# A change to a kernel

A Trainium2 kernel in raw Bass for eight cores. Each change is traced through the code before it is run; then its result is given, and at the end why.

## The inputs

From the reference program:

~~~python
D_MODEL = 1024
BATCH = 1
SEQ = 512
DEPTH = 1
HEAD_DIM = 128
GDN_HEADS = 4
GDN_QK = GDN_HEADS * HEAD_DIM
GDN_V = GDN_HEADS * HEAD_DIM
GDN_CONV = 4
GDN_CHUNK = 64
NSA_HEADS = 4
NSA_KV_GROUPS = 1
NSA_HPG = NSA_HEADS // NSA_KV_GROUPS
NSA_Q = NSA_HEADS * HEAD_DIM
NSA_KV = NSA_KV_GROUPS * HEAD_DIM
CMP_LEN = 32
CMP_STRIDE = 16
SLC_BLOCK = 64
SLC_TOPK = 16
WINDOW = 512
NSA_Q_BLOCK = 64
FORCE_SCORE = 1.0e4
MEM_LEN = 256
XA_HEADS = 4
XA_HEAD_DIM = D_MODEL // XA_HEADS
D_FF = ((8 * D_MODEL // 3 + 255) // 256) * 256
ROPE_THETA = 10000.0
LN_EPS = 1e-5
RMS_EPS = 1e-6
NEG = -1.0e30
ATTN_SCALE = HEAD_DIM ** -0.5
DN_ALPHA = (2 * DEPTH) ** 0.25
DN_BETA = (8 * DEPTH) ** -0.25
IN_SPLITS = (3 * GDN_QK, GDN_V, GDN_HEADS, GDN_HEADS, NSA_Q, 6 * NSA_KV, 3 * NSA_HEADS, D_MODEL, D_MODEL)
N_IN = sum(IN_SPLITS)
kernel_name = "hybrid_gdn_nsa_deepnorm_block"
~~~

The reference program's inputs, by name, type and shape, before any split over the cores:

~~~text
x: float32 [1, 512, 1024]
mem: float32 [1, 256, 1024]
positions: int32 [1, 512]
w_in: float32 [1, 1024, 5396]
gdn_conv_w: float32 [1, 4, 1536]
gdn_a_log: float32 [1, 4]
gdn_dt_bias: float32 [1, 4]
gdn_norm_w: float32 [1, 128]
cmp_pos_k: float32 [1, 32, 128]
cmp_pos_v: float32 [1, 32, 128]
cmp_k_w1: float32 [1, 4096, 128]
cmp_k_w2: float32 [1, 128, 128]
cmp_v_w1: float32 [1, 4096, 128]
cmp_v_w2: float32 [1, 128, 128]
w_up_gdn: float32 [1, 512, 1024]
w_up_nsa: float32 [1, 512, 1024]
w_mix_out: float32 [1, 1024, 1024]
ln1_g: float32 [1, 1024]
ln1_b: float32 [1, 1024]
xa_wq: float32 [1, 1024, 1024]
xa_wk: float32 [1, 1024, 1024]
xa_wv: float32 [1, 1024, 1024]
xa_wo: float32 [1, 1024, 1024]
ln2_g: float32 [1, 1024]
ln2_b: float32 [1, 1024]
ffn_w_gate: float32 [1, 1024, 2816]
ffn_w_up: float32 [1, 1024, 2816]
ffn_w_down: float32 [1, 2816, 1024]
ln3_g: float32 [1, 1024]
ln3_b: float32 [1, 1024]
~~~

## The kernel

This version passes the check below. Parts that the changes do not touch are left out, as marked.

~~~python
from contextlib import ExitStack
import numpy as np
import concourse.bass as bass
from concourse import mybir
F32 = mybir.dt.float32
F32R = mybir.dt.float32r
I32 = mybir.dt.int32
ALU = mybir.AluOpType
ACT = mybir.ActivationFunctionType
AX_X = mybir.AxisListType.X
NCORES = 8
P = 128
S, D, ML = 512, 1024, 256
T = S // NCORES
OWN = S - T
KD = D // P
R = S // P
H = 4
HD = 128
XH = 4
XD = D // XH
FF = 2816
FH = FF // 2
JF = FH // P
# ... lines 25 to 30 stand in the diff
CMP_LEN, CMP_STRIDE = 32, 16
N_CMP = S // CMP_STRIDE - CMP_LEN // CMP_STRIDE + 1
ALPHA = 2.0 ** 0.25
COL_QG, COL_K, COL_V, COL_Z = 0, H * HD, 2 * H * HD, 3 * H * HD
COL_A = 4 * H * HD
# ... lines 36 to 38 left out
COL_GA = COL_GN + 3 * H
COL_GB = COL_GA + D
C_IDENT, C_UPPER, C_ONES, C_PAIR, C_LEVEL = 0, P, 2 * P, 3 * P, 4 * P
# ... lines 42 to 52 left out
LEVELS = (4, 5, 6)
# ... lines 54 to 59 left out
N_WIN = 14
X_PARTS = (0, 2, 5, 7, 8)
STREAM = [("win", 0), ("win", 1), ("win", 2), ("q", 0), ("win", 3), ("q", 1), ("zn", 0), ("zn", 1), ("win", 4), ("zn", 2),
          ("zn", 3), ("win", 5), ("ga", 0), ("ga", 1), ("ga", 2), ("win", 6), ("ga", 3),
          ("gb", 0), ("gb", 1), ("cmp", 0), ("cmp", 1), ("cmp", 2), ("cmp", 3), ("gb", 2), ("gb", 3)]
STREAM += [(name, i) for name, loads in (("upb", 2), ("upa", 2), ("mix", 4), ("xq", 4), ("xk", 4),
                                         ("xv", 4), ("xo", 4), ("ff", 3 * KD), ("down", JF)) for i in range(loads)]
# ... lines 67 to 74 stand in the diff
    for n, load in enumerate(STREAM):
# ... lines 76 to 82 stand in the diff
    return slot, before, [slot[:n].count(slot[n]) + 1 for n in range(len(STREAM))]
SLOT, BEFORE, TURN = slots_in_order()
class Chain:
    def __init__(self, eng, sem):
        self.eng, self.sem, self.n = eng, sem, 0
    def do(self, ins):
        self.n += 1
        ins.then_inc(self.sem, 1)
    def wait(self):
        self.eng.wait_ge(self.sem, self.n)
# ... lines 93 to 99 stand in the diff
            return ctx.enter_context(nc.semaphore(name))
        KB = 1024
        base = 16512
        def reg(name, shape, at_kb, dt=F32):
            n = 4 * int(np.prod(shape[1:]))
            assert base + int(at_kb * KB) + n <= nc.sbuf_usable_end, (name, at_kb)
            return nc.alloc_sbuf_tensor_at(name, shape, dt, offset=base + int(at_kb * KB))
# ... lines 107 to 112 left out
        RT, AT = 17.25, 65.25
# ... lines 114 to 119 left out
        BT = AT + 48
        kvT = reg("kvT", [P, 2 * H, S], BT)
        nsaT = reg("nsaT", [P, 6, S], BT + 16)
        GT = BT + 28
# ... lines 124 to 128 left out
        XT = GT + 40
# ... lines 130 to 158 left out
        abg_w = reg("abg_w", [P, KD, 32], GT + 8)
        abgT = reg("abgT", [P, S], GT + 20)
        blk = reg("blk", [P, 2, CMP_LEN, 32], XT + 8)
        pn = reg("pn", [P, 4, S], AT + 8)
        pT = reg("pT", [P, 2, R, 2 * P], AT + 16)
# ... lines 164 to 212 stand in the diff
        s_x, s_ax, s_e, s_l, s_eb, g16, beta = (sm(88 + 16 * n, 16) for n in range(7))
        gcgl, egc, egl, etail = sm(200, 32), sm(232, 16), sm(248, 16), sm(264, 16)
        gsig = sm(280, 6)
# ... lines 216 to 222 left out
        ident, upper, ones, pair = const(C_IDENT), const(C_UPPER), const(C_ONES), const(C_PAIR)
# ... lines 224 to 226 left out
        banks = ctx.enter_context(nc.psum_tensor("banks", [P, 8, 512], F32))
        pb = [banks[:, n, :] for n in range(8)]
        x_loaded = [sem(f"x{n}_loaded") for n in range(4)]
        first_loaded = sem("first_loaded")
        slot_loaded = [sem(f"slot{n}_loaded") for n in range(NSLOT)]
        ring_used = sem("ring_used")
        cst_loaded, xown_loaded, mem_loaded, ln_rows, ln_gain, out_stored = (sem(k) for k in (
            "cst_loaded", "xown_loaded", "mem_loaded", "ln_rows", "ln_gain", "out_stored"))
        zeroed = sem("zeroed")
        decay_terms, decay_hi, decay_lo, sq_lo, ones_done = (sem(k) for k in (
            "decay_terms", "decay_hi", "decay_lo", "sq_lo", "ones_done"))
        pos_loaded = sem("pos_loaded")
        own_loaded, own_cut = sem("own_loaded"), sem("own_cut")
        x_hi, x_lo, w_hi, w_lo, win_ps, win_out = (sem(k) for k in ("x_hi", "x_lo", "w_hi", "w_lo", "win_ps", "win_out"))
        act_chain, dve_chain = sem("act_chain"), sem("dve_chain")
        abg_loaded, abg_t, abg_tcopied, abg_ps, abg_copied = (
            sem(k) for k in ("abg_loaded", "abg_t", "abg_tcopied", "abg_ps", "abg_copied"))
        rope_arg, rope_act, rope_done = sem("rope_arg"), sem("rope_act"), sem("rope_done")
        pads_zero, conv_done, kv_silu = sem("pads_zero"), sem("conv_done"), sem("kv_silu")
        sq_done, sq_ps, rln_done, rn_done, l2_done = (sem(k) for k in ("sq_done", "sq_ps", "rln_done", "rn_done", "l2_done"))
# ... lines 247 to 255 stand in the diff
        x_zero, diag_cut, blk_inv = sem("x_zero"), sem("diag_cut"), sem("blk_inv")
# ... lines 257 to 264 stand in the diff
        y_done = sem("y_done")
        turn_ps, turn_done = sem("turn_ps"), sem("turn_done")
        TURN_Y, TURN_N1, TURN_Q, TURN_O, TURN_N2 = 1, 2, 3, 4, 5
# ... lines 268 to 273 stand in the diff
        def head(h, n=P):
            return slice(h * n, (h + 1) * n)
        def chunk(c):
            return slice(c * P, (c + 1) * P)
# ... lines 278 to 299 left out
        def _(sp):
            def load(n):
                name, i = STREAM[n]
                if BEFORE[n] is not None:
                    old, old_i = STREAM[BEFORE[n]]
                    if old == "win":
                        sp.wait_ge(w_lo, 2 * old_i + 2)
                    else:
                        sp.wait_ge(ring_used, used(old, old_i))
                if name == "ff":
                    src = ffn_main[i // 3 * 2 + i % 3] if i % 3 < 2 else ffn_rest[i // 3]
                else:
                    src = ffn_down[i] if name == "down" else stream[n]
                sp.dma_start(slots[SLOT[n]][:, 0:src.shape[-1]], src).then_inc(slot_loaded[SLOT[n]], 16)
            def loads(first, end):
                for n in range(PLACE[first], PLACE[end]):
                    load(n)
            sp.dma_start(slots[0][:, 0:D], stream[0][:, 0:D]).then_inc(first_loaded, 16)
            def x_part(n):
                sp.dma_start(xraw[:, X_PARTS[n]:X_PARTS[n + 1], :], xT[:, X_PARTS[n]:X_PARTS[n + 1], :]).then_inc(x_loaded[n], 16)
            x_part(0)
            sp.dma_start(slots[0][:, D:2 * D], stream[0][:, D:2 * D]).then_inc(slot_loaded[0], 16)
            x_part(1)
            sp.dma_start(abg_w[:, :, :], w_abg).then_inc(abg_loaded, 16)
# ... lines 324 to 326 left out
            sp.dma_start(posi[:, :], pos[0].partition_broadcast(P)).then_inc(pos_loaded, 16)
            sp.dma_start(cst[:, :], table).then_inc(cst_loaded, 16)
            load(2)
            sp.dma_start(w2s[:, :, :], w2).then_inc(own_loaded, 16)
            loads(("q", 0), ("cmp", 1))
# ... lines 332 to 360 stand in the diff
                sp.wait_ge(ln_done, 4 + p + 1)
                sp.dma_start(out[:, part(p)], xn[:, part(p)]).then_inc(out_stored, 16)
            sp.wait_ge(out_stored, 32)
        @block.gpsimd
        def _(pool):
# ... lines 366 to 378 left out
                pool.affine_select(out=decay[:, h, :], in_=decay[:, h, :], compare_op=ALU.is_ge, fill=0.0,
                                   base=0, pattern=[[0, R], [1, P]], channel_multiplier=-1).then_inc(dmask_done, 1)
            w_low(N_WIN - 1)
# ... lines 382 to 388 stand in the diff
                                 odd(A2T.rearrange("p h s -> p (h s)"), l)).then_inc(a2_odd, 1)
# ... lines 390 to 396 stand in the diff
            def ring_wait(name, i):
                n = PLACE[name, i]
                pe.wait_ge(slot_loaded[SLOT[n]], 16 * TURN[n])
                return slots[SLOT[n]]
# ... lines 401 to 408 left out
            def window_step(n, k):
# ... lines 410 to 413 left out
                if k == KD - 1:
                    last.then_inc(win_ps, 1)
# ... lines 416 to 428 left out
            def half_load(bank, lhsT, name, i, first, last_load):
                w = ring_wait(name, i)
                for k in range(2):
                    for hf in range(2):
                        last = mm(pb[bank][head(hf, T), :], lhsT(2 * i + k), w[:, 1024 * k + 512 * hf:1024 * k + 512 * hf + 512],
                                  start=i == first and k == 0, stop=i == last_load and k == 1)
# ... lines 435 to 440 stand in the diff
                        wait_turned(turned, i)
                    half_load(bank, lhsT, name, i, -1 if on_residual else 0, loads - 1)
            def residual(bank, old):
                for hf in range(2):
                    mm(pb[bank][head(hf, T), :], alpha[:, head(hf, T)], old[:, :], start=True, stop=False)
# ... lines 446 to 453 left out
            def own_load(name, i):
                if name == "q":
# ... lines 456 to 459 left out
                    last.then_inc(ring_used, 1)
                else:
                    half_load({"zn": 5, "ga": 6, "gb": 7}[name], own, name, i, 0, 3)
            def key_norm(h):
# ... lines 464 to 472 left out
                mm(pb[2 + h % 2], ones_r[:, :], sq_h[:, h % 2, :], start=False, stop=True).then_inc(sq_ps, 1)
# ... lines 474 to 611 left out
            def turn_branch_values(n):
# ... lines 613 to 615 left out
                last.then_inc(vs_ps, 1)
# ... lines 617 to 622 left out
            pe.wait_ge(win_out, N_WIN)
# ... lines 624 to 636 left out
            pe.wait_ge(vs_done, 1)
            pe.wait_ge(hc4_done, 1)
            mm(pb[6][:, 0:64], hc4[:, :], sel, start=True, stop=True).then_inc(h_ps, 1)
            for h in range(H):
                merge(1, h, h)
            pe.wait_ge(qn_roped, 1)
            pe.wait_ge(win_roped, 2)
            scores(0)
# ... lines 645 to 651 stand in the diff
                    last = turn(pb[h][:, chunk(c)], Xinv[:, h, chunk(c)], ident)
                last.then_inc(y_ps, 1)
            pe.wait_ge(kc_done, 3)
            for g in range(2):
                last = mm(pb[6][:, head(g, 32)], q_rows(g), kcmpT[:, :], start=True, stop=True)
            last.then_inc(cs_ps, 1)
            scores(1)
            for h in range(H):
# ... lines 660 to 663 left out
                last.then_inc(z_ps, 1)
# ... lines 665 to 672 left out
            pe.wait_ge(vs_done, 2)
# ... lines 674 to 684 left out
            def v_intra(c):
                if c >= 2:
                    pe.wait_ge(v_done, 2 * (c - 1))
# ... lines 688 to 698 left out
            v_intra(0).then_inc(v_ps, 1)
            pe.wait_ge(wt_done, H)
            for c in range(R):
                if c:
                    for h in range(H):
                        if h % 2 == 0:
                            pe.wait_ge(st_done, 2 * (c - 1) + h // 2 + 1)
                        last = mm(pb[c % 2][:, head(h)], wTneg[:, h, chunk(c)], state[:, h, :], start=False,
                                  stop=h == H - 1)
                    last.then_inc(v_ps, 1)
# ... lines 709 to 718 left out
                if c < R - 1:
                    for h in range(H):
                        if h % 2 == 0:
                            pe.wait_ge(v_done, 2 * c + h // 2 + 1)
                        last = mm(pb[2][:, head(h)], ktail[:, h, chunk(c)], vnew[:, h, :], start=True, stop=True)
                    last.then_inc(st_ps, 1)
# ... lines 725 to 728 left out
            pe.wait_ge(qdec_done, 1)
            for h in range(H):
                mm(pb[3][:, head(h, T)], state[:, h, :], q_dec[:, h, :], start=h == 0, stop=False)
            pe.wait_ge(v_done, 2 * R)
            for h in range(H):
                last = mm(pb[3][:, head(h, T)], vnew[:, h, :], attn[:, h, :], start=False, stop=h == H - 1)
# ... lines 735 to 747 stand in the diff
                rows = slice(32 * (n - 1), 32 * (n - 1) + KD)
                for j in range(4):
                    for hf in range(2):
                        pick = ident[rows, rows][:, 4 * hf + j:4 * hf + j + 1].to_broadcast([KD, T])
                        last = mm(pb[NORM_BANKS[n - 1][v]][head(hf, T), chunk(j)], pick,
                                  cst[rows, C_NORMS + P * v:C_NORMS + P * (v + 1)], start=True, stop=True)
                last.then_inc(ln_rows, 1)
            def norm_turn(n, stat_bank, bank_pair):
                norm_rows(n, 0)
# ... lines 757 to 768 stand in the diff
                for j in range(4):
                    last = turn(pb[h][:, chunk(j)], qkH[:, h, chunk(j)], ident)
                last.then_inc(qkt_ps, 1)
# ... lines 772 to 781 left out
            def mix_memory(g, ks):
                pe.wait_ge(pt_done, 4 + g + 1)
                for k in ks:
                    for m in range(2):
                        at = (k % 2) * ML + g * P
                        last = mm(pb[k // 2][:, at:at + P], mN[:, m, chunk(k)], pxT[:, m, chunk(g)], start=m == 0, stop=m == 1)
                    if g == 1 and k % 2:
                        last.then_inc(pm_ps, 1)
            for h in range(XH):
                if h < 2:
                    wait_turned(TURN_Q, h)
                half_load(4 + h, lambda k: xqT[:, k % 4, k // 4, :], "xk", h, h, h)
# ... lines 794 to 806 stand in the diff
            mix_memory(1, range(KD))
            for n in range(4):
                w = ring_wait("xv", n)
# ... lines 810 to 818 left out
                last.then_inc(ring_used, 1)
# ... lines 820 to 822 left out
            for k in range(KD):
                x = xnT[:, k % 4, k // 4, :]
                for i in range(3):
                    if 3 * k + i in (0, 2):
                        wait_turned(TURN_N2, (3 * k + i) // 2)
                    w = ring_wait("ff", 3 * k + i)
# ... lines 829 to 838 left out
                    last.then_inc(ring_used, 1)
# ... lines 840 to 857 left out
        def _(act):
# ... lines 859 to 919 left out
            def log_norm(h):
                act.wait_ge(sq_ps, h + 1)
# ... lines 922 to 939 left out
            act.wait_ge(conv_done, 2 * H)
            act.activation(kvT[:, H:2 * H, :], kvT[:, H:2 * H, :], ACT.Silu).then_inc(kv_silu, 1)
            act.wait_ge(l2_done, 1)
            act.wait_ge(ring_used, used("q", 1))
            act.activation(qraw[0:T + GDN_CONV - 1, :], pb[4][0:T + GDN_CONV - 1, :], ACT.Copy).then_inc(own_out, 1)
            act.wait_ge(ring_used, used("zn", 3))
            act.activation(znraw[:, :], pb[5], ACT.Copy).then_inc(own_out, 1)
            tile_out(9)
            for h in range(H):
                act.wait_ge(decay_terms, h + 1)
                act.activation(gh[:, h, :], decay[:, h, :], ACT.Copy).then_inc(decay_hi, 1)
            for h in range(H):
                act.wait_ge(v_tps, h + 1)
                act.activation(vnat[:, h, :], pb[2 + h % 2], ACT.Copy).then_inc(vn_done, 1)
            act.wait_ge(own_turn_ps, 1)
            act.wait_ge(kn_done, 2 * H)
            act.activation(qrT, pb[4].rearrange("p (h t) -> p h t", h=H)[:, :, 0:T + GDN_CONV - 1], ACT.Copy).then_inc(own_turned, 1)
            act.wait_ge(own_turn_ps, 2)
            act.activation(znT, pb[5].rearrange("p (h t) -> p h t", h=H), ACT.Copy).then_inc(own_turned, 1)
            tile_out(10)
            for h in range(H):
# ... lines 961 to 967 stand in the diff
            tile_out(11)
            act.wait_ge(sq_ps, H + 1)
            ch.link(act.activation(qrn[:, :, :], pb[5][:, 0:H * T].rearrange("p (h t) -> p h t", h=H), ACT.Ln,
                                   scale=float(HD), bias=eps_q))
            act.activation(qrn[:, :, :], qrn[:, :, :], ACT.Exp, scale=-0.5).then_inc(qrn_done, 1)
            act.wait_ge(a2_done, H)
            for a in range(2):
                out_piece, in_piece = diag_pieces(a)
                act.activation(out_piece, in_piece, ACT.Copy).then_inc(diag_cut, 1)
# ... lines 977 to 979 left out
            for a in range(2):
                out_piece, in_piece = inverse_pieces(a)
                act.activation(out_piece, in_piece, ACT.Copy).then_inc(blk_inv, 1)
            tile_out(13)
            act.wait_ge(ring_used, used("cmp", 3))
            act.activation(hc4[:, :], pb[4][:, 0:P], ACT.Copy).then_inc(hc4_done, 1)
            act.wait_ge(ring_used, used("ga", 3))
            act.activation(gA[:, :], pb[6], ACT.Sigmoid).then_inc(own_out, 1)
            def odd_turned(n, k, h):
                act.wait_ge(y_ps, H * n + k + 1)
                act.activation(Yodd[:, h, :, :].rearrange("p n i -> p (n i)"), pb[h][:, 0:2 * P], ACT.Copy).then_inc(yi_done, 1)
            for h in range(H):
                odd_turned(0, h, h)
            act.wait_ge(ring_used, used("gb", 3))
            act.activation(gB[:, :], pb[7], ACT.Sigmoid).then_inc(own_out, 1)
            act.activation(zT[:, :, :], znT[:, :, 0:T], ACT.Silu).then_inc(own_turned, 1)
            def branch_values(n):
                act.wait_ge(vs_ps, n + 1)
                act.activation(vn[:, n, :], pb[6 + n], ACT.Copy).then_inc(vs_done, 1)
# ... lines 999 to 1002 left out
            act.wait_ge(h_ps, 1)
            act.activation(hcmpT[:, :], pb[6][:, 0:64], ACT.Silu).then_inc(h_done, 1)
            act.activation(warm, eps_ln, ACT.Exp)
            for h in range(H):
                act.wait_ge(y_ps, 2 * H + h + 1)
                act.activation(Yinv[:, h, :], pb[h], ACT.Copy).then_inc(yi_done, 1)
# ... lines 1009 to 1020 left out
            for h in range(H):
                act.wait_ge(wt_ps, h + 1)
                act.activation(wTneg[:, h, P:S], pb[h][:, P:S], ACT.Copy, scale=-1.0).then_inc(wt_done, 1)
# ... lines 1024 to 1029 left out
            act.activation(pcT[:, :], pb[3][0:32, 0:2 * P], ACT.Copy).then_inc(ct_done, 1)
# ... lines 1031 to 1033 left out
            act.wait_ge(o_ps, 1)
            o3 = pb[3][:, 0:H * T].rearrange("p (h t) -> p h t", h=H)
            act.activation(oT[:, :, :], o3, ACT.Copy).then_inc(osq_done, 1)
# ... lines 1037 to 1043 stand in the diff
                for p in range(2):
# ... lines 1045 to 1051 stand in the diff
                act.activation(gain_rows[:, :], pb[NORM_BANKS[n - 1][0]], ACT.Copy).then_inc(ln_gain, 1)
                act.wait_ge(ln_var, n)
# ... lines 1054 to 1063 stand in the diff
                act.activation(qkH[:, h, :], pb[4 + h], ACT.Copy).then_inc(qk_done, 1)
            def qk_turned(h):
                act.wait_ge(qkt_ps, h + 1)
                act.activation(qk5[:, :, :, h, :], pb[h].rearrange("p (j f t) -> p j f t", j=4, f=2),
                               ACT.Copy).then_inc(qkt_done, 1)
# ... lines 1069 to 1073 left out
            for g in range(2):
# ... lines 1075 to 1078 left out
                act.activation(pxT[:, :, chunk(g)], pb[7][:, 0:ML].rearrange("p (m q) -> p m q", m=2),
                               ACT.Copy).then_inc(pt_done, 1)
            act.wait_ge(ring_used, used("xv", 3))
            for p in range(2):
                act.activation(yH[:, part(p)], pb[7][:, part(p)], ACT.Copy).then_inc(halves_out, 1)
# ... lines 1084 to 1086 left out
            for b in range(3):
                act.wait_ge(ring_used, used("ff", 3 * KD - 3 + b // 2 * 2))
                act.activation(silu_t[:, FA[b]:FA[b] + FB[b]], pb[FF_BANK[0][b]][:, 0:FB[b]], ACT.Silu).then_inc(ff_silu, 1)
            for i in range(3):
                act.wait_ge(ht_ps, i + 1)
                n = min(4, JF - 4 * i)
                act.activation(hT[:, 4 * i:4 * i + n, :, :].rearrange("p j f t -> p (j f t)"), pb[HT_BANK[i]][:, 0:n * P],
                               ACT.Copy).then_inc(ht_done, 1)
            std(3)
        @block.vector
        def _(dve):
# ... lines 1098 to 1129 left out
            def conv(n):
# ... lines 1131 to 1133 left out
                for tap in range(1, GDN_CONV):
                    c = 3 * H * tap + col
                    ins = dve.scalar_tensor_tensor(out=kvT[:, n, :], in0=pads[:, n % 4, 13 + tap:13 + tap + S],
# ... lines 1137 to 1194 left out
            def rope_keys(i):
                dve.wait_ge(win_out, 2 * H + i + 1)
                if i:
                    dve.wait_ge(win_roped, i)
# ... lines 1199 to 1219 left out
            def own_conv():
# ... lines 1221 to 1223 left out
                dve.wait_ge(win_roped, 2)
                ch.link(dve.tensor_tensor(qT[:, :, :], qrT[:, :, 0:T], tap_of(0), ALU.mult))
                for tap in range(1, GDN_CONV):
                    ch.link(dve.tensor_tensor(q_t[:, :, :], qrT[:, :, tap:tap + T], tap_of(tap), ALU.mult))
                    ins = dve.tensor_tensor(qT[:, :, :], qT[:, :, :], q_t[:, :, :], ALU.add)
# ... lines 1229 to 1235 stand in the diff
            def blocks(n):
                dve.wait_ge(win_out, 2 * H + 2 + n + 1)
                for a in range(2):
                    seg = nsaT[:, n, :].rearrange("p (m l) -> p l m", l=CMP_STRIDE)[:, :, a:a + N_CMP]
                    place = vecT[:, nv + 32 * n + 16 * a:nv + 32 * n + 16 * a + 16].unsqueeze(2).to_broadcast([P, 16, N_CMP])
                    dve.tensor_tensor(blk[:, n, 16 * a:16 * a + 16, 0:N_CMP], seg, place, ALU.add).then_inc(blk_done, 1)
# ... lines 1242 to 1260 left out
            def inverse_of_blocks():
# ... lines 1262 to 1265 left out
                dve.wait_ge(qrn_done, 1)
                dve.tensor_tensor(qn[:, :, :], qT[:, :, :], qrn[:, :, :], ALU.mult).then_inc(q_l2, 1)
# ... lines 1268 to 1353 left out
            def spread(n, h):
                dve.wait_ge(z_ps, H * n + H)
                dve.tensor_tensor(Zodd[:, h, :, :, :],
                                  pb[5][:, chunk(h)].rearrange("p (n j) -> p n j", n=2).unsqueeze(2).to_broadcast([P, 2, 2, T]),
                                  level(LEVELS[n]).unsqueeze(1).to_broadcast([P, 2, 2, T]), ALU.mult).then_inc(zi_done, 1)
# ... lines 1359 to 1364 left out
            dve.wait_ge(qdec_done, 1)
# ... lines 1366 to 1370 left out
            dve.tensor_tensor(qnT[:, :, :], qnT[:, :, :], q_t2[:, :, :], ALU.add).then_inc(qn_roped, 1)
# ... lines 1372 to 1374 left out
                x_odd_copy(5, h)
            for h in range(H):
                spread(1, h)
# ... lines 1378 to 1384 stand in the diff
            dve.wait_ge(kc_done, 1)
            rope(kcmpT[:, 0:N_CMP], cosT[:, ends], lambda a, b: sinX[a:b, ends], kcmp_t[:, 0:N_CMP], kc_done)
            dve.wait_ge(cs_ps, 1)
            for g in range(2):
                ch.link(dve.tensor_tensor(pc[:, g, :], pb[6][:, head(g, 32)], cmpadd, ALU.add))
                ch.link(dve.tensor_reduce(nst[:, 12 + g:13 + g], pc[:, g, :], AX_X, ALU.max))
                dve.tensor_scalar(pc[:, g, :], pc[:, g, :], nst[:, 12 + g:13 + g], None, ALU.subtract).then_inc(cs_sub, 1)
            for h in range(H):
                dve.wait_ge(z_ps, 2 * H + h + 1)
# ... lines 1394 to 1404 left out
            for c in range(R):
                dve.wait_ge(v_ps, c + 1)
                if c:
                    dve.wait_ge(st_ps, c)
                for p in range(2):
                    two = slice(2 * p, 2 * p + 2)
                    dve.tensor_tensor(vnew[:, two, :], pb[c % 2][:, part(p)].rearrange("p (h d) -> p h d", h=2),
                                      beta[:, c * H + 2 * p:c * H + 2 * p + 2].unsqueeze(2).to_broadcast([P, 2, HD]),
                                      ALU.mult).then_inc(v_done, 1)
                if c < R - 1:
                    probs(c + 1)
                    dve.wait_ge(st_ps, c + 1)
                    for p in range(2):
                        two = slice(2 * p, 2 * p + 2)
                        ps = pb[2][:, part(p)].rearrange("p (h d) -> p h d", h=2)
                        if c == 0:
                            dve.tensor_copy(state[:, two, :], ps).then_inc(st_done, 1)
                        else:
                            dve.tensor_tensor(state[:, two, :], state_dec[:, two, :], ps, ALU.add).then_inc(st_done, 1)
# ... lines 1424 to 1481 left out
def constant_table(core, vecs, dt_bias, a_log, norms):
# ... lines 1483 to 1493 left out
    half = np.arange(P) % 2
# ... lines 1495 to 1499 left out
    before = S - (core + 1) * T
# ... lines 1501 to 1510 left out
    half = P // 2
# ... lines 1512 to 1518 left out
def weight_stream(w_in, cmp_k_w1, cmp_v_w1, w_up_gdn, w_up_nsa, w_mix_out, xa_wq, xa_wk, xa_wv, xa_wo):
# ... lines 1520 to 1527 left out
    cmp = np.stack([cmp_k_w1, cmp_v_w1]).reshape(2, 2, 16, P, P).transpose(1, 0, 3, 2, 4).reshape(4, P, 2048)
    loads = {"win": window, "q": q, "zn": rows(zn), "ga": rows(w_in[:, COL_GA:COL_GA + D]),
             "gb": rows(w_in[:, COL_GB:COL_GB + D]), "cmp": cmp, "upb": rows(w_up_nsa), "upa": rows(w_up_gdn),
             "mix": rows(w_mix_out), "xq": rows(xa_wq), "xk": rows(xa_wk.T), "xv": rows(xa_wv), "xo": rows(xa_wo)}
    return np.ascontiguousarray(np.stack([loads[name][i] for name, i in STREAM[:N_RING_STREAM]]))
def kernel(x, mem, positions, w_in, gdn_conv_w, gdn_a_log, gdn_dt_bias, gdn_norm_w, cmp_pos_k, cmp_pos_v,
# ... lines 1534 to 1537 left out
    x, mem, positions, w_in = (np.asarray(a) for a in (x, mem, positions, w_in))
    w = w_in[0]
    stream = weight_stream(w, *(np.asarray(a)[0] for a in (cmp_k_w1, cmp_v_w1, w_up_gdn, w_up_nsa, w_mix_out, xa_wq, xa_wk,
                                                           xa_wv, xa_wo)))
    gate, up, down = (np.asarray(a)[0] for a in (ffn_w_gate, ffn_w_up, ffn_w_down))
    halves = [a.reshape(KD, P, 2, FH) for a in (gate, up)]
    wide = np.stack([a[..., 0:1024].reshape(KD, P, 2, 2, 512).transpose(0, 1, 3, 2, 4) for a in halves], axis=1)
    ffn_main = np.ascontiguousarray(wide.reshape(2 * KD, P, 2048))
    ffn_rest = np.ascontiguousarray(np.stack([a[..., 1024:] for a in halves], axis=2).reshape(KD, P, 4 * FB[2]))
    ffn_down = np.ascontiguousarray(down.reshape(2, JF, P, D).transpose(1, 2, 0, 3).reshape(JF, P, 2 * D))
    logits = np.concatenate([w[:, COL_A:COL_A + 2 * H], w[:, COL_GN:COL_GN + 3 * H]], axis=1)
    norms = [np.asarray(a)[0] for a in (ln1_g, ln1_b, ln2_g, ln2_b, ln3_g, ln3_b)]
    shared = {
        "w_abg": np.ascontiguousarray(np.pad(logits, ((0, 0), (0, 12))).reshape(KD, P, 32).transpose(1, 0, 2)),
# ... lines 1552 to 1558 stand in the diff
    in_maps = []
    for core in range(NCORES):
        end = (core + 1) * T
        window = np.zeros((S, D), x.dtype)
        window[S - end:] = x[0, :end]
        places = np.zeros((1, S), positions.dtype)
        places[:, S - end:] = positions[:, :end]
        in_maps.append({
# ... lines 1567 to 1573 stand in the diff
    out = nc.dram_tensor("out", (P, D // 2), F32, kind="ExternalOutput").ap()
    build(nc, *args, out)
    res = run_bass_kernel_spmd(nc, in_maps, core_ids=list(range(NCORES)))
    rows = []
    for core in range(NCORES):
        o = res.results[core]["out"]
        rows.append(np.concatenate([o[:T], o[T:]], axis=1))
    return np.concatenate(rows, axis=0)[None]
~~~

## The check

Each version is built for the chip and then run in the instruction-level simulator with its race detector on. The run must end, and the outputs must be finite and agree with the reference within bounds. A version can fail by a data race, a semaphore race, a deadlock, NaN or inf, wrong values, a read of memory that it has not written, or a refusal by the build. The simulator fills memory that was never written with NaN and refuses most reads of bytes that still belong to an earlier tile. The race detector takes semaphore waits and drains, with what follows from them, as order. Queue order serves between TensorE's matmuls and transposes, except in the row-tile case below; on another engine it does not order a compute instruction's write after an earlier compute instruction's read, whatever the distance. It also counts as data races, when nothing orders them, two engines on one PSUM bank and 32-partition quadrant, reads included; two matmuls from different row tiles of one tiling mode into one bank and quadrant; and two Pool instructions in which different Q7 cores both read or both write the same 16 partitions, the cores being counted from each operand's start partition. A wait on an engine's compute instruction covers its earlier compute instructions. Most reads of SBUF or PSUM bytes last written under another tensor's name are refused, padding included.

## Change 1, to the kernel above

~~~diff
--- before.py
+++ after.py
@@ -25,6 +25,7 @@
 FB, FA = (512, 512, 384), (0, 512, 1024)
 FF_BANK, HT_BANK = ((3, 4, 5), (0, 1, 2)), (6, 0, 1)
 NORM_BANKS = ((2, 3), (4, 5), (2, 3))
+MEMORY_ORDER, MEMORY_BANK = ((0, 0), (1, 0), (0, 1), (1, 1)), (1, 4, 1, 5)
 NEG = -1.0e30
 LN_EPS, RMS_EPS = 1e-5, 1e-6
 GDN_CONV = 4
@@ -67,8 +68,9 @@
 PLACE = {load: n for n, load in enumerate(STREAM)}
 N_RING_STREAM = PLACE["ff", 0]
 NRING = 6
-FRESH = {("cmp", 1): 6, ("upb", 0): 7, ("xq", 0): 8, ("xq", 1): 9, ("xq", 2): 10, ("xq", 3): 11, ("xk", 0): 12, ("xk", 1): 13,
-         ("xk", 2): 14, ("xk", 3): 15, ("xv", 0): 16, ("xv", 1): 17, ("ff", 10): 18, ("ff", 11): 19}
+FRESH = {("cmp", 1): 6, ("upb", 0): 7, ("mix", 0): 8, ("xq", 1): 9, ("xq", 2): 10, ("xq", 3): 11, ("xk", 0): 12, ("xk", 1): 13,
+         ("xk", 2): 14, ("xk", 3): 15, ("xv", 0): 16, ("xv", 1): 17, ("xv", 2): 18, ("xv", 3): 19, ("ff", 11): 20}
+HELD = {("ff", 12): ("upa", 0)}
 NSLOT = NRING + len(FRESH)
 def slots_in_order():
     slot, before, oldest = [], [], 0
@@ -76,7 +78,12 @@
         if n < NRING or load in FRESH:
             slot.append(n if n < NRING else FRESH[load])
             before.append(None)
+        elif load in HELD:
+            slot.append(slot[PLACE[HELD[load]]])
+            before.append(None)
         else:
+            if STREAM[oldest] in HELD.values():
+                oldest += 1
             slot.append(slot[oldest])
             before.append(oldest)
             oldest += 1
@@ -93,7 +100,7 @@
     def link(self, ins):
         self.do(ins)
         self.wait()
-def build(nc, xT, x_own, pos, w_abg, stream, ffn_main, ffn_rest, ffn_down, w2, memT, memN, table, out):
+def build(nc, xT, x_own, pos, w_abg, stream, ffn_main, ffn_rest, ffn_down, w2, memT, table, out):
     ctx = ExitStack()
     with ctx:
         def sem(name):
@@ -164,49 +171,49 @@
         vn = reg("vn", [P, 2, S], AT + 24)
         gA = reg("gA", [P, 512], AT + 28)
         gB = reg("gB", [P, 512], AT + 30)
-        xown = reg("xown", [P, 512], AT + 32)
+        xown = reg("xown", [P, 512], XT + 6)
         qraw = reg("qraw", [P, 512], XT + 16)
         znraw = reg("znraw", [P, 512], XT + 18)
         qrT = ktail[:, :, (R - 1) * P:(R - 1) * P + T + GDN_CONV - 1]
         znT = kdec[:, :, 0:P]
         qT, q_t, qrn, qn = (reg(name, [P, H, T], XT + 20 + n) for n, name in enumerate(("qT", "q_t", "qrn", "qn")))
-        q_dec = reg("q_dec", [P, H, T], AT + 39.25)
-        zT = reg("zT", [P, H, T], AT + 40.25)
-        qnT = reg("qnT", [P, H, T], AT + 41.25)
-        q_t2 = reg("q_t2", [P, H, T], AT + 45.25)
-        attn = reg("attn", [P, H, T], AT + 44.25)
+        q_dec = reg("q_dec", [P, H, T], AT + 35)
+        zT = reg("zT", [P, H, T], AT + 36)
+        qnT = reg("qnT", [P, H, T], XT + 25)
+        q_t2 = reg("q_t2", [P, H, T], AT + 38)
+        attn = reg("attn", [P, H, T], AT + 34)
         expq = reg("expq", [P, H, T], XT + 25)
-        oT = reg("oT", [P, H, T], AT + 46.25)
-        kcmpT = reg("kcmpT", [P, 32], AT + 47.25)
-        kcmp_t = reg("kcmp_t", [P, 32], AT + 47.375)
-        hcmpT = reg("hcmpT", [P, 64], AT + 47.5)
-        hc4 = reg("hc4", [P, P], AT + 34)
-        vcmp = reg("vcmp", [32, HD], AT + 34.5)
-        pc = reg("pc", [P, 2, 32], AT + 35)
-        pcT = reg("pcT", [32, 2 * P], AT + 38)
+        oT = reg("oT", [P, H, T], AT + 37)
+        kcmpT = reg("kcmpT", [P, 32], AT + 33.25)
+        kcmp_t = reg("kcmp_t", [P, 32], AT + 33.375)
+        hcmpT = reg("hcmpT", [P, 64], AT + 33.5)
+        hc4 = reg("hc4", [P, P], AT + 32)
+        vcmp = reg("vcmp", [32, HD], AT + 32.5)
+        pc = reg("pc", [P, 2, 32], AT + 33)
+        pcT = reg("pcT", [32, 2 * P], AT + 39)
         w2s = reg("w2s", [P, 2, HD], XT + 24)
-        o_sq = reg("o_sq", [P, H, T], AT + 36)
-        obT = reg("obT", [P, H, T], AT + 37)
-        gain_rows = reg("gain_rows", [P, 512], AT + 34)
+        o_sq = reg("o_sq", [P, H, T], AT + 39)
+        obT = reg("obT", [P, H, T], AT + 38)
+        gain_rows = reg("gain_rows", [P, 512], XT + 6)
         yH = reg("yH", [P, 512], AT + 24)
         yT = reg("yT", [P, 4, 2, T], AT + 26)
-        xn = reg("xn", [P, 512], AT + 42)
-        xnT = reg("xnT", [P, 4, 2, T], AT + 44)
-        xqH = reg("xqH", [P, 512], AT + 46)
+        xn = reg("xn", [P, 512], AT + 36)
+        xnT = reg("xnT", [P, 4, 2, T], AT + 38)
+        xqH = reg("xqH", [P, 512], XT + 24)
         xqT = reg("xqT", [P, 4, 2, T], BT + 24)
-        hT = reg("hT", [P, JF, 2, T], AT + 36)
+        hT = reg("hT", [P, JF, 2, T], AT + 24)
         mT = reg("mT", [P, KD, ML], GT)
-        mN = reg("mN", [P, 2, D], GT + 8)
         qkH = reg("qkH", [P, XH, 512], XT)
         pmT = reg("pmT", [P, KD, ML], XT)
         qkT = reg("qkT", [P, KD, XH, T], AT + 28)
         px = reg("px", [P, 2, ML], BT + 26)
         pxT = reg("pxT", [P, 2, ML], XT + 24)
         silu_t = reg("silu_t", [P, FH], XT)
-        hH = reg("hH", [P, FH], AT + 28)
-        SLOT_AT = [RT + 8 * n for n in range(NRING)] + [BT + 8, BT, AT, BT + 16, 9.25, GT + 32, GT + 16, GT + 24, XT + 8, XT + 16,
-                                                        AT + 8, AT + 16, GT, GT + 8]
+        hH = reg("hH", [P, FH], AT + 29.5)
+        SLOT_AT = [RT + 8 * n for n in range(NRING)] + [BT + 8, BT, AT + 40, AT, BT + 16, 9.25, GT + 8, GT + 32, GT + 16, GT + 24,
+                                                        XT + 8, XT + 16, AT + 8, AT + 16, GT]
         slots = [reg(f"slot{n}", [P, 2048], at) for n, at in enumerate(SLOT_AT)]
+        mN = slots[SLOT[PLACE["upa", 0]]].rearrange("p (m d) -> p m d", m=2)
         def sm(a, n):
             return small[:, a:a + n]
         dtb, alog, abg = cst[:, C_DTB:C_DTB + 4], cst[:, C_ALOG:C_ALOG + 4], sm(8, 80)
@@ -247,9 +254,9 @@
         scal_dve, scal_act, g_ready, gc_ps, gc_done = (sem(k) for k in ("scal_dve", "scal_act", "g_ready", "gc_ps", "gc_done"))
         k_ps, v_tps, kn_done, vn_done = (sem(k) for k in ("k_ps", "v_tps", "kn_done", "vn_done"))
         own_out, own_turn_ps, own_turned, qn_roped = (sem(k) for k in ("own_out", "own_turn_ps", "own_turned", "qn_roped"))
-        qconv_done, qrn_done, q_l2, qdec_done = (sem(k) for k in ("qconv_done", "qrn_done", "q_l2", "qdec_done"))
-        win_roped, blk_done, hc4_done, h_ps, h_done, kc_ps, kc_done, vs_ps, vs_done = (sem(k) for k in (
-            "win_roped", "blk_done", "hc4_done", "h_ps", "h_done", "kc_ps", "kc_done", "vs_ps", "vs_done"))
+        qrn_done, q_l2, qdec_done = (sem(k) for k in ("qrn_done", "q_l2", "qdec_done"))
+        win_roped, blk_done, hc4_done, h_ps, h_done, kc_done, vs_ps, vs_done = (sem(k) for k in (
+            "win_roped", "blk_done", "hc4_done", "h_ps", "h_done", "kc_done", "vs_ps", "vs_done"))
         gcb_ps, dmin_done, expq_done, dexp_done, dmask_done, kq_ps, attn_done, kk_ps, a2_done = (sem(k) for k in (
             "gcb_ps", "dmin_done", "expq_done", "dexp_done", "dmask_done", "kq_ps", "attn_done", "kk_ps", "a2_done"))
         a2_odd, x_odd = sem("a2_odd"), sem("x_odd")
@@ -257,8 +264,8 @@
         diag_back = sem("diag_back")
         z_ps, zi_done, x_ps, xi_done, y_ps, yi_done, wt_ps, wt_done = (sem(k) for k in (
             "z_ps", "zi_done", "x_ps", "xi_done", "y_ps", "yi_done", "wt_ps", "wt_done"))
-        v_ps, v_done, st_ps, st_done, o_ps, osq_done, osq_ps, orn_done, oa_done = (sem(k) for k in (
-            "v_ps", "v_done", "st_ps", "st_done", "o_ps", "osq_done", "osq_ps", "orn_done", "oa_done"))
+        v_ps, v_done, st_ps, st_done, o_ps, osq_done, orn_done, oa_done = (sem(k) for k in (
+            "v_ps", "v_done", "st_ps", "st_done", "o_ps", "osq_done", "orn_done", "oa_done"))
         cs_ps, cs_sub, cs_exp, cs_p, ct_ps, ct_done = (sem(k) for k in ("cs_ps", "cs_sub", "cs_exp", "cs_p", "ct_ps", "ct_done"))
         s_ps, s_masked, s_max, s_exp, s_p, pt_ps, pt_done, ob_ps, ob_done = (sem(k) for k in (
             "s_ps", "s_masked", "s_max", "s_exp", "s_p", "pt_ps", "pt_done", "ob_ps", "ob_done"))
@@ -268,6 +275,7 @@
         ln_stat, ln_ps, ln_var, ln_std, ln_done = (sem(k) for k in ("ln_stat", "ln_ps", "ln_var", "ln_std", "ln_done"))
         halves_out, qk_done, qkt_ps, qkt_done = (sem(k) for k in ("halves_out", "qk_done", "qkt_ps", "qkt_done"))
         pm_ps, pm_done = sem("pm_ps"), sem("pm_done")
+        mt_ps, mn_done = sem("mt_ps"), sem("mn_done")
         ff_silu, ff_done, ht_ps, ht_done = (sem(k) for k in ("ff_silu", "ff_done", "ht_ps", "ht_done"))
         def used(name, i):
             return sum(load[0] != "win" for load in STREAM[:PLACE[name, i] + 1])
@@ -332,29 +340,33 @@
             sp.wait_ge(v_tps, H)
             loads(("cmp", 1), ("upb", 0))
             sp.wait_ge(kq_ps, 1)
-            loads(("upb", 0), ("xq", 0))
+            loads(("upb", 0), ("mix", 0))
+            sp.wait_ge(win_ps, N_WIN)
+            loads(("mix", 0), ("xq", 1))
             sp.wait_ge(z_ps, 2 * H)
-            load(PLACE["xq", 0])
+            load(PLACE["xq", 1])
             sp.wait_ge(vs_ps, 2)
-            load(PLACE["xq", 1])
+            load(PLACE["xq", 2])
             sp.wait_ge(qn_roped, 1)
             sp.wait_ge(kc_done, 3)
-            load(PLACE["xq", 2])
+            load(PLACE["xq", 3])
+            sp.wait_ge(z_ps, H * len(LEVELS))
+            load(PLACE["xk", 0])
             sp.wait_ge(own_turned, 3)
             sp.wait_ge(wt_ps, H)
-            load(PLACE["xq", 3])
+            load(PLACE["xk", 1])
             sp.wait_ge(st_ps, R - 1)
-            load(PLACE["xk", 0])
+            load(PLACE["xk", 2])
             sp.wait_ge(v_ps, R)
-            loads(("xk", 1), ("xv", 0))
+            loads(("xk", 3), ("xv", 2))
             sp.wait_ge(pt_ps, 4)
-            load(PLACE["xv", 0])
+            load(PLACE["xv", 2])
             sp.wait_ge(ob_ps, 1)
-            loads(("xv", 1), ("ff", 10))
+            loads(("xv", 3), ("ff", 11))
             sp.wait_ge(s_ps, 6)
-            load(PLACE["ff", 10])
+            load(PLACE["ff", 11])
             sp.wait_ge(pm_ps, 4)
-            loads(("ff", 11), ("down", 0))
+            loads(("ff", 12), ("down", 0))
             for j in range(JF):
                 load(PLACE["down", j])
             for p in range(2):
@@ -382,7 +394,6 @@
             pool.wait_ge(gcb_ps, H)
             pool.memset(Xinv[:, :, :], 0.0).then_inc(x_zero, 1)
             pool.wait_ge(win_ps, N_WIN)
-            pool.dma_start(xown[:, :], x_own).then_inc(xown_loaded, 16)
             pool.wait_ge(a2_done, H)
             for l in (4, 5):
                 pool.tensor_copy(A2Todd[:, l % 2, :, :, :].rearrange("p h c (q b) -> p (h c q) b", b=1 << l),
@@ -390,7 +401,7 @@
             pool.wait_ge(attn_done, 1)
             pool.dma_start(mT[:, :, :], memT).then_inc(mem_loaded, 16)
             pool.wait_ge(z_ps, H * len(LEVELS))
-            pool.dma_start(mN[:, :, :], memN).then_inc(mem_loaded, 16)
+            pool.dma_start(xown[:, :], x_own).then_inc(xown_loaded, 16)
         @block.tensor
         def _(pe):
             mm, turn = nc.tensor.matmul, nc.tensor.transpose
@@ -435,6 +446,13 @@
                 last.then_inc(ring_used, 1)
             def wait_turned(n, p):
                 pe.wait_ge(turn_done, 2 * (n - 1) + p + 1)
+            def turn_memory(batch, bank):
+                m, half = MEMORY_ORDER[batch]
+                if batch == 0:
+                    pe.wait_ge(mem_loaded, 16)
+                for j in range(4):
+                    last = turn(pb[bank][:, chunk(j)], mT[:, 4 * half + j, chunk(m)], ident)
+                last.then_inc(mt_ps, 1)
             def halves(bank, lhsT, name, loads, turned=None, on_residual=False):
                 for i in range(loads):
                     if turned and i < 2:
@@ -645,7 +663,7 @@
             pe.wait_ge(h_done, 1)
             pe.wait_ge(own_loaded, 16)
             mm(pb[6][:, 0:32], w2s[:, 0, :], hcmpT[:, 0:32], start=True, stop=True)
-            mm(pb[6][0:32, 64:192], hcmpT[:, 32:64], w2s[:, 1, :], start=True, stop=True).then_inc(kc_ps, 1)
+            mm(pb[6][0:32, 64:192], hcmpT[:, 32:64], w2s[:, 1, :], start=True, stop=True).then_inc(h_ps, 1)
             for h in range(H):
                 pe.wait_ge(xi_done, H + h + 1)
                 for c in range(R):
@@ -735,13 +753,14 @@
             last.then_inc(o_ps, 1)
             branch(1, range(R)).then_inc(ob_ps, 1)
             pe.wait_ge(osq_done, 2)
-            mm(pb[1][:, 0:H * T], ones, o_sq.rearrange("p h t -> p (h t)"), start=True, stop=True).then_inc(osq_ps, 1)
+            mm(pb[1][:, 0:H * T], ones, o_sq.rearrange("p h t -> p (h t)"), start=True, stop=True).then_inc(sq_ps, 1)
             pe.wait_ge(ob_done, 1)
             halves(5, lambda h: obT[:, h, :], "upb", 2)
             pe.wait_ge(oa_done, 1)
             halves(6, lambda h: oT[:, h, :], "upa", 2)
             pe.wait_ge(xown_loaded, 16)
             residual(7, xown)
+            turn_memory(0, MEMORY_BANK[0])
             turn_halves((0, 4), yH, y_done, 1)
             halves(7, lambda k: yT[:, k % 4, k // 4, :], "mix", 4, turned=TURN_Y, on_residual=True)
             def norm_rows(n, v):
@@ -757,12 +776,18 @@
                 pe.wait_ge(ln_stat, n)
                 mm(pb[stat_bank][:, 0:2], pair, lnag, start=True, stop=True).then_inc(ln_ps, 1)
                 norm_rows(n, 1)
+                if n == 1:
+                    pe.wait_ge(turn_done, 2)
+                    turn_memory(1, MEMORY_BANK[1])
                 if n < 3:
-                    for _ in range(2):
+                    for _ in range(n):
                         mm(pb[bank_pair[0]][:, 0:256], ident, cst[:, 0:256], start=True, stop=True)
                     turn_halves(bank_pair, xn, ln_done, n)
             norm_turn(1, 0, (1, 5))
             halves(2, lambda k: xnT[:, k % 4, k // 4, :], "xq", 4, turned=TURN_N1)
+            pe.wait_ge(mn_done, 1)
+            for batch in (2, 3):
+                turn_memory(batch, MEMORY_BANK[batch])
             turn_halves((3, 0), xqH, halves_out, 1)
             def turn_qk(h):
                 pe.wait_ge(qk_done, h + 1)
@@ -794,13 +819,13 @@
                 if h:
                     turn_qk(h - 1)
             pe.wait_ge(qkt_done, 2)
-            pe.wait_ge(mem_loaded, 32)
             mem_scores(0)
             turn_qk(3)
             residual(6, xn)
             pe.wait_ge(qkt_done, 4)
             mem_scores(1)
             turn_px(0)
+            pe.wait_ge(mn_done, 4)
             mix_memory(0, range(4))
             turn_px(1)
             mix_memory(0, range(4, KD))
@@ -961,7 +986,7 @@
                 act.wait_ge(dmin_done, h + 1)
                 act.activation(expq[:, h, :], pb[2 + h % 2][:, OWN:S], ACT.Exp).then_inc(expq_done, 1)
                 act.activation(decay[:, h, :], decay[:, h, :], ACT.Exp).then_inc(dexp_done, 1)
-            act.wait_ge(qconv_done, 1)
+            act.wait_ge(conv_done, 2 * H + 1)
             act.activation(qT[:, :, :], qT[:, :, :], ACT.Silu).then_inc(kv_silu, 1)
             act.wait_ge(kv_silu, 3)
             act.activation(q_t[:, :, :], qT[:, :, :], ACT.Square).then_inc(sq_done, 1)
@@ -1037,7 +1062,7 @@
             act.activation(o_sq[:, :, :], o3, ACT.Square).then_inc(osq_done, 1)
             act.wait_ge(ob_ps, 1)
             act.activation(obT[:, :, :], pb[4][:, 0:2 * P].rearrange("p (h t) -> p h t", h=H), ACT.Copy).then_inc(ob_done, 1)
-            act.wait_ge(osq_ps, 1)
+            act.wait_ge(sq_ps, H + 2)
             act.activation(o_sq[:, :, :], pb[1][:, 0:H * T].rearrange("p (h t) -> p h t", h=H), ACT.Sqrt,
                            scale=1.0 / HD, bias=eps_rms).then_inc(orn_done, 1)
             def turned(n, tile, bank_pair):
@@ -1045,7 +1070,13 @@
                     act.wait_ge(turn_ps, 2 * (n - 1) + p + 1)
                     act.activation(tile[:, 2 * p:2 * p + 2, :, :].rearrange("p j f t -> p (j f t)"),
                                    pb[bank_pair[p]][:, 0:256], ACT.Copy).then_inc(turn_done, 1)
+            def memory_turned(batch):
+                m, half = MEMORY_ORDER[batch]
+                act.wait_ge(mt_ps, batch + 1)
+                act.wait_ge(ring_used, used("upa", 0))
+                act.activation(mN[:, m, 512 * half:512 * half + 512], pb[MEMORY_BANK[batch]], ACT.Copy).then_inc(mn_done, 1)
             turned(TURN_Y, yT, (0, 4))
+            memory_turned(0)
             def std(n):
                 act.activation(warm, eps_ln, ACT.Sqrt)
                 act.wait_ge(ln_rows, 2 * n - 1)
@@ -1054,10 +1085,13 @@
                 act.activation(lnsd, lnd, ACT.Sqrt, bias=eps_ln).then_inc(ln_std, 1)
             std(1)
             turned(TURN_N1, xnT, (1, 5))
+            memory_turned(1)
             act.wait_ge(ring_used, used("xq", 3))
             for p in range(2):
                 act.activation(xqH[:, part(p)], pb[2][:, part(p)], ACT.Copy).then_inc(halves_out, 1)
             turned(TURN_Q, xqT, (3, 0))
+            for batch in (2, 3):
+                memory_turned(batch)
             qk5 = qkT.rearrange("p (f j) h t -> p j f h t", f=2)
             def qk_out(h):
                 act.wait_ge(ring_used, used("xk", h))
@@ -1229,7 +1263,7 @@
                     if tap < GDN_CONV - 1:
                         ch.link(ins)
                     else:
-                        ins.then_inc(qconv_done, 1)
+                        ins.then_inc(conv_done, 1)
             own_conv()
             nv = GDN_CONV * 3 * H
             dve.memset(blk[:, :, :, N_CMP:32], 0.0).then_inc(blk_done, 1)
@@ -1378,7 +1412,7 @@
             for h in range(H):
                 merged(1, h, h)
             masked(0)
-            dve.wait_ge(kc_ps, 1)
+            dve.wait_ge(h_ps, 2)
             dve.tensor_copy(kcmpT[:, :], pb[6][:, 0:32]).then_inc(kc_done, 1)
             dve.tensor_copy(vcmp[:, :], pb[6][0:32, 64:192]).then_inc(kc_done, 1)
             ends = slice(CMP_LEN - 1, S, CMP_STRIDE)
@@ -1552,7 +1586,6 @@
         "stream": stream, "ffn_main": ffn_main, "ffn_rest": ffn_rest, "ffn_down": ffn_down,
         "w2": np.ascontiguousarray(np.stack([np.asarray(cmp_k_w2)[0], np.asarray(cmp_v_w2)[0]], axis=1)),
         "memT": np.ascontiguousarray(mem[0].T.reshape(KD, P, ML).transpose(1, 0, 2)),
-        "memN": np.ascontiguousarray(mem[0].reshape(2, P, D).transpose(1, 0, 2)),
     }
     vecs = np.concatenate([np.asarray(gdn_conv_w)[0].reshape(-1, P), np.asarray(cmp_pos_k)[0], np.asarray(cmp_pos_v)[0],
                            np.asarray(gdn_norm_w)], axis=0)
@@ -1567,7 +1600,7 @@
             "xT": np.ascontiguousarray(window.T.reshape(KD, P, S).transpose(1, 0, 2)),
             "x_own": in_halves(x[0, end - T:end]), "pos": places, **shared, "table": constant_table(core, vecs, np.asarray(gdn_dt_bias), np.asarray(gdn_a_log), norms)})
     nc = bacc.Bacc("TRN2", target_bir_lowering=False, num_devices=NCORES)
-    names = ("xT", "x_own", "pos", "w_abg", "stream", "ffn_main", "ffn_rest", "ffn_down", "w2", "memT", "memN",
+    names = ("xT", "x_own", "pos", "w_abg", "stream", "ffn_main", "ffn_rest", "ffn_down", "w2", "memT",
              "table")
     args = [nc.dram_tensor(n, in_maps[0][n].shape, mybir.dt.from_np(in_maps[0][n].dtype), kind="ExternalInput").ap()
             for n in names]
~~~

### Trace

1. Hunks in order.
- Constants: `MEMORY_ORDER`, `MEMORY_BANK = (1, 4, 1, 5)`.
- `FRESH` reshuffled to slots 6..20, and `HELD` keeps upa 0's slot for ff 12.
- `slots_in_order`: HELD branch and a skip of `oldest`. `build` loses `memN`.
- Addresses: xown and gain_rows to XT+6; qnT to XT+25; xqH to XT+24; xn, xnT, hT, hH and many small tiles move inside AT+24..40; SLOT_AT has 15 extra entries; mN becomes a view of a slot.
- Semaphores: qconv_done folds into conv_done, kc_ps into h_ps, osq_ps into sq_ps; mt_ps and mn_done are new.
- SP: load points shift. Pool: the xown DMA replaces the memN DMA.
- PE: `turn_memory` batches 0..3 in banks 1, 4, 1, 5; fillers go from 2 to n. ACT: `memory_turned`. DVE: merged semaphores. Host: memN removed.

2. Slots, by hand. STREAM indices: cmp 0 is 19, cmp 1 is 20, upb 25-26, upa 27-28, mix 29-32, xq 33-36, xk 37-40, xv 41-44, xo 45-48, ff 49-72, down 73-83. cmp 0 takes slot 1, cmp 1 slot 6, upb 0 slot 7, upb 1 slot 0 (old 18). upa 0 takes slot 1 (old 19), upa 1 slot 6, mix 0 slot 8, mix 1..3 slots 2..4, xq 0 slot 5. xo 0 takes slot 7, xo 1 slot 0; at xo 2 `oldest` is 27, in `HELD.values()`, so it goes to 28 and slot 6. xo 3 takes slot 8, ff 0 slot 2, ff 10 slot 15, ff 11 fresh slot 20, ff 12 slot 1, ff 13 slot 16. The last, down 10, takes slot 16 before 62. FRESH has 15 entries and SLOT_AT has 6 + 15. `TURN` counts slot 1's earlier loads, so ff 12's semaphore target is right.

3. Is mN overwritten early by ff 12, which carries no BEFORE wait? SP issues it after `sp.wait_ge(pm_ps, 4)`. `mix_memory(1, ...)` increments at k = 1, 3, 5, 7, so 4 means every mN matmul of both groups is over. Before the write, ACT waits `ring_used` for upa 0, so the weights have been read. The view writes under the slot's own name, and PE reads after `pe.wait_ge(mn_done, 4)`. Closed.

4. Merged semaphores. conv_done: the wait for 2 * H sits before the wait for 2 * H + 1, and own_conv follows the window convolutions on the one DVE chain as far as the printed lines go. h_ps: 1 from hc4, 2 after both w2 matmuls; the second increment needs h_done, which needs the first. sq_ps: H keys, H + 1 for q, H + 2 for o, all PE in program order, and the Trainium skill's TensorE page says matmuls complete in that order. Closed.

5. mT is at GT..GT+8: loaded after attn_done, read by all four batches after `pe.wait_ge(mem_loaded, 16)`. xk 0 now sits at GT+8 after z_ps 12, where memN was loaded after the same wait. ff 11 lands at GT after s_ps 6, past batches 2 and 3 on PE. Fits; mem_scores' body is left out.

6. SBUF overlaps. xown and gain_rows share XT+6..8. The residual reads xown before `norm_rows(1, 0)` increments ln_rows, and ACT writes gain_rows after that count. qkH later covers XT..8, but its matmuls need xqT, which comes through ln_done. qnT shares XT+25 with expq; `dve.wait_ge(qdec_done, 1)` stands before the rope lines. hT is 5632 bytes, AT+24..29.5, and hH is AT+29.5..35, clear of xn at AT+36 and slot 8 at AT+40. pcT and o_sq now share AT+39; the read of pcT is in left-out lines, so that pair stays undecided.

7. PSUM bank 1. PE's `turn_memory(0, 1)` follows `pe.wait_ge(oa_done, 1)`, and oa_done needs the Sqrt's orn_done, so the older read of bank 1 is over. Batch 0 writes all 512 columns and increments mt_ps. ACT runs `turned(TURN_Y, yT, (0, 4))`, giving turn_done 1 and 2, and only then `memory_turned(0)`, which reads `pb[1]` and gives mn_done 1.

8. Who next writes bank 1? In `norm_turn(1, 0, (1, 5))` PE does: norm_rows(1, 0) into bank 2; wait ln_stat 1; the pair matmul into bank 0; norm_rows(1, 1) into bank 3; `pe.wait_ge(turn_done, 2)`; batch 1 into bank 4; then, once for n = 1, `mm(pb[bank_pair[0]][:, 0:256], ident, ...)`, where bank_pair[0] is 1. So a filler writes bank 1, columns 0..255, all quadrants.

9. Does any wait put that filler after ACT's read of bank 1? turn_done 2 is given by the ACT instruction before memory_turned(0), so it covers nothing of that read. The mix waits are turn_done 1 and 2, the same. ring_wait concerns DMA. ln_stat 1 comes from DVE. `pe.wait_ge(mn_done, 1)` exists, but after norm_turn and the xq halves, ahead of batches 2 and 3: later than the filler.

10. Could ln_stat carry it? ACT's next increment after mn_done 1 is ln_gain in std(1), which waits ln_rows 1. DVE would have to wait on ln_gain before its statistics. Those lines are left out. The printed flow gives no reason: gain rows scale a value that needs the mean, and the mean comes after ln_stat, through ln_ps. Statistics of bank 7 need only the mix matmuls. So the link is open.

11. The other uses of these banks. turn_halves((1, 5)) waits ln_done, which needs ln_std, given by ACT after memory_turned(0), so the real transposes are ordered; only the filler precedes that link. Batch 1 in bank 4: ACT's yT read of bank 4 is turn_done 2, waited for. Batches 2 and 3 in banks 1 and 5 come after the xq halves waited for both TURN_N1 copies. The qk matmuls reuse bank 4 through xqT's turn, which ACT issues after memory_turned(1). Mem scores and mixes follow mn_done 4 or qkt_done, which ACT gives later.

12. Weight of the filler. The PSUM page of the Trainium skill says a TensorE write and a ScalarE read on one bank and quadrant collide, and that nothing arbitrates. In time ACT probably reads long before, during the mix matmuls, but the check takes order from semaphores. The filler would also overwrite data that mN may still need.

13. Forecast: a data race on PSUM bank 1, the norm 1 filler matmul against the ACT copy of memory batch 0. It holds on every schedule unless the unseen DVE statistics wait on ln_gain. The pcT and o_sq overlap ranks second as undecided; slots, HELD and merged semaphores hold.

Verdict before the run: it fails with a data race (chance of passing: 17 in 100).

### Result

The version failed with a data race.

~~~text
PsumBankConflict: PSUM bank conflict (core 0): PE WRITE(banks) and the earlier Activation READ(banks) both use PSUM bank 1, partitions 0-31, and nothing orders them: the earlier instruction is Activation instruction #132 and engine PE is only synchronized with Activation instructions through #131.
Prior Instruction I-2193 : ACT Activation wait:S[ring_used]>=21 out=[dt.float32@slot1_148_set:[[2048, 128], [1, 512]]] in=[dt.float32@banks_set+512:[[4096, 128], [1, 512]], 0, 1, 0] func=ActivationFunctionType.Copy  update:S[mn_done]++1
Current Instruction I-1457 :  PE Matmult out=[dt.float32@banks_set+512:[[4096, 128], [1, 256]]] in=[dt.float32@cst_49_set:[[1942, 128], [1, 256]], dt.float32@cst_49_set:[[1942, 128], [1, 128]]] start_tensor_calc=True stop_tensor_calc=True tile_size=(128, 128) tile_position=(0, 0) 
~~~

## Trying a fix

Steps 8 and 9: PE I-1457 is the filler; ACT #132, I-2193, is batch 0's copy, and PE knows only #131. Wait for mn_done 1 there. The same slip: turn_done 6 precedes batch 3's copy from bank 5, which xk 1 overwrites; it needs mn_done 4.

~~~diff
--- before.py
+++ after.py
@@ -778,5 +778,5 @@
                 norm_rows(n, 1)
                 if n == 1:
-                    pe.wait_ge(turn_done, 2)
+                    pe.wait_ge(mn_done, 1)
                     turn_memory(1, MEMORY_BANK[1])
                 if n < 3:
@@ -816,4 +816,6 @@
                 if h < 2:
                     wait_turned(TURN_Q, h)
+                if h == 1:
+                    pe.wait_ge(mn_done, 4)
                 half_load(4 + h, lambda k: xqT[:, k % 4, k // 4, :], "xk", h, h, h)
                 if h:
~~~

The copy that gives mn_done 1 follows both yT copies on ACT, so one wait frees banks 4 and 1. Before the xk 1 load, mn_done 4 frees bank 5. Neither wait can deadlock: the batches are issued earlier on PE, and their copies need nothing later from PE. No memory or count changes. The remaining risk is a moved address whose readers stand in left-out lines, such as slot 8 or the shared AT + 39. Chance of passing: 82 in 100.

The patched version passed the check.

The run confirms that both waits fit without deadlock; it was not run on a chip. The patch cures the reported race. The bank 5 wait follows from the printed lines, but no run tested it alone. Batch 1 now waits for batch 0's copy, though bank 4 needs only turn_done 2. With turn_done 2 kept ahead of batch 1, the first wait could stand just ahead of the filler. The wait before xk 1 gives up no overlap that the rule allows, since xk 1 writes the bank that batch 3's copy reads.

## Why change 1 failed

The rule is that no two engines may touch one PSUM bank and quadrant unordered; it comes from the message and the Trainium skill's PSUM page. Before the change no memory copy read bank 1. Its last reader in the printed lines before the fillers was ACT's Sqrt, which the waits of the mix loads for turn_done 1 and 2 covered, as the yT copies follow it on ACT.

On a chip the filler has the right to overwrite batch 0's columns 0 to 255 before they are copied, or to collide with the copy; the usual timing makes that likely rare (not run).

The trace in hindsight. Steps 7 to 9 decided it. The message closes the doubt of step 10, which rested on left-out DVE lines: ln_stat carries no order for this copy.

Step 11 sets out to clear the other uses of these banks but leaves one out: it clears the qk matmuls for bank 4 alone, while the xk loop also writes bank 5. No run reported that pair; it is read from the code, and the patched version orders it.

The pcT and o_sq doubt rested on left-out lines; the patched version keeps those addresses and passed.

To carry over. When transposes borrow a PSUM bank, check that the next TensorE write to the same quadrants of that bank, fillers included, is ordered after the copy that empties it. A wait on the copy, or on any later compute instruction of ACT, gives that order; a wait on the ACT instruction just before the copy does not.
